# A change to a kernel

A Trainium2 kernel in raw Bass. Each change is traced through the code before it is run; then its result is given, and at the end why.

## The inputs

From the reference program:

~~~python
D_MODEL = 1024
BATCH = 1
SEQ = 256
DEPTH = 2
A_QK_DIM = 64
A_V_DIM = 2 * A_QK_DIM
A_WIDTH = D_MODEL // 2
A_HEADS = A_WIDTH // A_V_DIM
Q_BLOCK = 128
ROPE_THETA = 10000.0
POOL_WINDOWS = (2, 4, 8, 16)
B_WIDTH = D_MODEL // 2
POOL_GROUP = B_WIDTH // len(POOL_WINDOWS)
AB_IN = 3 * A_WIDTH + B_WIDTH
C_DIM = 128
C_HEADS = D_MODEL // C_DIM
C_IN = 4 * D_MODEL
CHUNK = 64
D_FF = ((8 * D_MODEL // 3 + 255) // 256) * 256
ALPHA = (2 * DEPTH) ** 0.25
BETA = (8 * DEPTH) ** -0.25
LN_EPS = 1e-5
N_AB = (DEPTH + 1) // 2
N_C = DEPTH // 2
kernel_name = "diffattn_pool_hgrn2_macaron_deepnorm"
_drawn_inputs = setup_inputs
def setup_inputs(seed: int = 0) -> dict:
    key = jax.random.key(seed)
    ks = jax.random.split(key, 20)
    def n(k, shape, s):
        return jax.random.normal(k, shape, jnp.float32) * s
    x = n(ks[0], (BATCH, SEQ, D_MODEL), 1.0)
    offsets = jax.random.randint(ks[1], (BATCH, 1), 0, 4096, dtype=jnp.int32)
    positions = offsets + jnp.arange(SEQ, dtype=jnp.int32)[None, :]
    return {
        "x": x,
        "positions": positions,
        "ln_gain": 1.0 + n(ks[2], (DEPTH, 3, D_MODEL), 0.05),
        "ln_bias": n(ks[3], (DEPTH, 3, D_MODEL), 0.02),
        "ffn1_w_in": n(ks[4], (DEPTH, D_MODEL, 2 * D_FF), D_MODEL ** -0.5),
        "ffn1_w_out": n(ks[5], (DEPTH, D_FF, D_MODEL), BETA * D_FF ** -0.5),
        "ffn2_w_in": n(ks[6], (DEPTH, D_MODEL, 2 * D_FF), D_MODEL ** -0.5),
        "ffn2_w_out": n(ks[7], (DEPTH, D_FF, D_MODEL), BETA * D_FF ** -0.5),
        "ab_w_in": n(ks[8], (N_AB, D_MODEL, AB_IN), D_MODEL ** -0.5),
        "ab_w_o": n(ks[9], (N_AB, A_WIDTH + B_WIDTH, D_MODEL), BETA * (A_WIDTH + B_WIDTH) ** -0.5),
        "diff_lambda": n(ks[10], (N_AB, 4, A_QK_DIM), 0.1),
        "diff_subln": 1.0 + n(ks[11], (N_AB, A_V_DIM), 0.05),
        "pool_w": n(ks[12], (N_AB, len(POOL_WINDOWS), POOL_GROUP, POOL_GROUP), POOL_GROUP ** -0.5),
        "pool_scale": 1.0 + n(ks[13], (N_AB, B_WIDTH), 0.1),
        "c_w_in": n(ks[14], (N_C, D_MODEL, C_IN), D_MODEL ** -0.5),
        "c_w_o": n(ks[15], (N_C, D_MODEL, D_MODEL), BETA * D_MODEL ** -0.5),
        "c_norm": 1.0 + n(ks[16], (N_C, C_DIM), 0.05),
        "hgrn_gamma": n(ks[17], (DEPTH, D_MODEL), 0.1),
    }
def setup_inputs(seed=0):
    import zlib
    import numpy as np
    out = dict(_drawn_inputs(seed))
    spreads = {}
    factors = {'diff_subln': 5.021, 'pool_scale': 2.676, 'c_norm': 5.266, 'hgrn_gamma': 8.0}
    for name, (base, spread) in spreads.items():
        noise = np.random.default_rng([zlib.crc32(name.encode()), seed]).standard_normal(out[name].shape)
        drawn = base * np.exp(spread * noise) if base else spread * noise
        out[name] = __import__('jax').numpy.asarray(drawn.astype(out[name].dtype))
    for name, factor in factors.items():
        out[name] = (out[name] * factor).astype(out[name].dtype)
    return out
~~~

## The kernel

This version passes the check below. Parts that the changes do not touch are left out, as marked.

~~~python
from contextlib import ExitStack
import concourse.bass as bass
from concourse import mybir
ALU = mybir.AluOpType
ACT = mybir.ActivationFunctionType
AX = mybir.AxisListType
F32 = mybir.dt.float32
F32R = mybir.dt.float32r
I32 = mybir.dt.int32
U8 = mybir.dt.uint8
P = 128
D = 1024
SEQ = 256
TT = SEQ // P
KB = D // P
# ... lines 16 to 23 left out
RAW = 3
RING = 6
# ... lines 26 to 32 left out
SM_SCALE = 64 ** -0.5
# ... lines 34 to 44 left out
def build(nc, x, positions, ln_gain, ln_bias, ffn1_w_in, ffn1_w_out, ffn2_w_in, ffn2_w_out, ab_w_in, ab_w_o,
          diff_lambda, diff_subln, pool_w, pool_scale, c_w_in, c_w_o, c_norm, hgrn_gamma, consts, out):
    with ExitStack() as ctx:
# ... lines 48 to 55 left out
        xT_hi = sb("xT_hi", [P, KB, SEQ], F32R)
# ... lines 57 to 60 left out
        ln_gb = sb("ln_gb", [P, 2, D])
# ... lines 62 to 78 left out
        ssq = sb("ssq", [P, 2, 8])
        kq_own = sb("kq_own", [P, 2, TT, 2])
        pos_i = sb("pos_i", [P, TT], I32)
        psum = ctx.enter_context(nc.psum_tensor("psum", [P, 8, 512], F32))
        bank = [psum[:, i] for i in (0, 1, 4, 5, 2, 3, 6, 7)]
        pair = [psum[:, 2 * i:2 * i + 2] for i in (0, 2, 1, 3)]
        Y = [bank[0:2], bank[2:4]]
        G = bank[4:6]
# ... lines 87 to 91 left out
        chunk_done = [sem(f"chunk_done{t}") for t in range(TT)]
        silu_ready, hid_ready, hidT_done, hidT_hi, hidT_lo = (
            sem("silu_ready"), sem("hid_ready"), sem("hidT_done"), sem("hidT_hi_ready"), sem("hidT_lo_ready"))
        y_done, var_ready, rstd_ready, x_ready = sem("y_done"), sem("var_ready"), sem("rstd_ready"), sem("x_ready")
# ... lines 96 to 98 left out
        S = {n: sem(n) for n in (
            "ab_tables_landed", "pool_tables_landed", "angles_ready", "sincos_ready", "lambda_products", "lambda_exps",
            "rope_done", "u_ready", "v_ready", "qkT_done", "qkT_ready",
            "scores_done", "maxima_ready", "probs_ready", "weights_ready", "weightsT_done", "weightsT_ready", "o_done",
# ... lines 103 to 118 stand in the diff
            if name in ORDER:
                phases[name] = at
                at += n
        N_UNITS = at
        AHEAD = 3
        FFN = {"F0": (0, ffn1_w_in, ffn1_w_out), "F1": (0, ffn2_w_in, ffn2_w_out),
# ... lines 125 to 130 left out
        CHUNKS_BEFORE, n = {}, 0
# ... lines 132 to 151 left out
        def region(a, *shape):
            n = 1
            for s in shape:
                n *= s
            v = arena[:, a:a + n]
            if len(shape) == 2:
                v = v.rearrange("p (a b) -> p a b", a=shape[0])
            if len(shape) == 3:
                v = v.rearrange("p (a b c) -> p a b c", a=shape[0], b=shape[1])
            return v
# ... lines 162 to 182 left out
        wts = [ln_gb[:, 0, 0:256].rearrange("p (h k) -> p h k", h=2),
               ln_gb[:, 0, 512:1024].rearrange("p (h k) -> p h k", h=2)]
        wT = [ln_gb[:, 1, 0:256].rearrange("p (h b f) -> p h b f", h=2, b=1),
              ln_gb[:, 1, 512:1024].rearrange("p (h b f) -> p h b f", h=2, b=2)]
        score = [pair[0][:, :, 0:2 * P].rearrange("p c (h k) -> p c h k", h=2),
                 pair[1].rearrange("p c (h k) -> p c h k", h=2)]
# ... lines 189 to 196 stand in the diff
        levels_both = psum[:, 4:8].rearrange("p (t b) f -> p t b f", b=2)
        state = region(6912, P)
        kq_tmp = region(8192, 2, P)
        klT = region(7040, P)
        o_hi_heads = region(7168, TT, 512)
        stage = region(4096, N_DECAY + NL, P)
        gam = region(1536, 2, D)
        lb_tmp = region(7168, D)
        o_half = [ffn_tok[:].rearrange("p a t f -> p (a t f)").rearrange("p (t f) -> p t f", t=TT), o_hi_heads]
        LV = [pair[1], pair[3]]
        Y_MIX = {"AB": [bank[4:6], bank[0:2]], "C": [bank[4:6], bank[2:4]]}
        @block.sync
        def _(sp):
            def load_gate_up(n, n_static, w, kh, c):
                load_halves(n, n_static, w, kh, 2, 0, c)
            def load_halves(n, n_static, w, kh, parts, g0, c):
                if not (type(n) is int and n < RAW):
                    sp.wait_ge(lo_ready, n - RAW + 1)
                dst = raw[:, n_static % RAW].rearrange("p (k g f) -> p k g f", k=4, g=2)
                src = w.rearrange("(k p) (g f) -> p k g f", p=P, g=parts)
                for g in range(2):
                    sp.dma_start(dst[:, :, g], src[:, 4 * kh:4 * kh + 4, g0 + g, bass.ds(c * FC, FC)]
                                 ).then_inc(raw_landed[n_static % RAW], 16)
# ... lines 220 to 224 left out
            for name in ORDER:
                s0 = phases[name]
                if name in FFN:
                    layer, w_in, w_out = FFN[name]
# ... lines 229 to 247 left out
                else:
                    w_in, w_out, order = ((ab_w_in[0], ab_w_o[0], AB_CHUNKS) if name == "AB"
                                          else (c_w_in[0], c_w_o[0], C_CHUNKS))
# ... lines 251 to 265 stand in the diff
                        load_rows(n, n, w_out, m)
            scaled = 4 * len(ORDER) - 4
            for t, parts in ((0, 2), (1, 4)):
                for cs in columns(parts):
                    scaled += 1
                    sp.wait_ge(x_ready, scaled)
# ... lines 272 to 274 left out
        def _(act):
            steps = [0]
            def step(ins):
                steps[0] += 1
                ins.then_inc(act_step, 1)
                act.wait_ge(act_step, steps[0])
            def split_hi(n, i=None):
                slot, use = n % RAW, n // RAW
                if n >= N_UNITS:
                    return
                if i is None:
                    act.wait_ge(raw_landed[slot], 32 * (use + 1))
                    if n >= RING:
                        used, value, _ = used_by[n - RING]
                        act.wait_ge(used, value)
                else:
                    used, value, per_iteration = used_by[n - RING]
                    act.wait_ge(raw_landed[slot], i * (32 * RING // RAW) + 32 * (use + 1))
                    act.wait_ge(used, i * per_iteration + value)
                nc.scalar.copy(w_hi[:, n % RING], raw[:, slot]).then_inc(hi_ready, 1)
            def xT_split(m, t):
                for h in range(2):
                    act.wait_ge(xT_done, 4 * m + 2 * t + h + 1)
                    nc.scalar.copy(xT_hi[:, 4 * h:4 * h + 4, t * P:(t + 1) * P],
                                   T[h].rearrange("p (k f) -> p k f", k=4)).then_inc(xT_hi_ready, 1)
            def ffn_silu(name, t, c, g):
                act.wait_ge(chunk_done[t], c + (CHUNKS_BEFORE[name] + 1))
                nc.scalar.activation(ffn_tok[:, 0, t], g[:, 0:FC], ACT.Silu).then_inc(silu_ready, 1)
# ... lines 303 to 351 left out
            def mix_ab(m):
# ... lines 353 to 362 left out
                for i in range(4):
                    act.wait_ge(S["qkT_done"], i + 1)
                    nc.scalar.activation((qT, kT)[i // 2][:, :, (i % 2) * P:(i % 2 + 1) * P],
                                         bank[i].rearrange("p (h f) -> p h f", h=4), ACT.Copy,
                                         scale=(SM_SCALE, 1.0)[i // 2]).then_inc(S["qkT_ready"], 1)
# ... lines 368 to 386 left out
                for g in range(4):
                    act.wait_ge(S["poolT_done"], g // 2 + 1)
                    nc.scalar.activation(xT_hi[:, 4 + g], bank[4 + g // 2][:, (g % 2) * SEQ:(g % 2 + 1) * SEQ],
                                         ACT.Copy, scale=cols[:, 2 + g:3 + g]).then_inc(S["poolT_hi"], 1)
# ... lines 391 to 396 left out
                for t in range(TT):
                    act.wait_ge(S["oT_done"], t + 1)
                    nc.scalar.activation(xT_hi[:, 0:4, t * P:(t + 1) * P],
                                         bank[2 + t].rearrange("p (h f) -> p h f", h=4),
                                         ACT.Copy, scale=cols[:, 0:1]).then_inc(S["oT_hi"], 1)
                split_hi(s0 + AHEAD + 11)
            def exps(it):
# ... lines 404 to 407 left out
                for c in range(2):
                    for h in range(2):
                        ins = nc.scalar.activation(probs[t][:, c, h], score[t][:, c, h], ACT.Exp,
                                                   bias=sm_max[:, t, c, h:h + 1],
                                                   accum_out=sm_sum[:, t, c, 2 * hp + h:2 * hp + h + 1])
                ins.then_inc(S["probs_ready"], 1)
            def u_copy(t):
                act.wait_ge(chunk_done[t], CHUNKS_BEFORE["AB"] + 4)
                nc.scalar.copy(u_tok[:, t], G[t]).then_inc(S["u_ready"], 1)
# ... lines 417 to 421 left out
            def squares(t):
                act.wait_ge(S["o_done"], t + 1)
                for h in range(HEADS_A):
                    col = 4 * t + h
                    ins = nc.scalar.activation(arena[:, 4096 + col * P:4096 + (col + 1) * P],
                                               T[t][:, h * P:(h + 1) * P], ACT.Square,
                                               accum_out=ssq[:, 0, col:col + 1])
# ... lines 429 to 493 stand in the diff
                step(nc.scalar.activation(logf, logf, ACT.Ln))
                if g >= 2:
                    act.wait_ge(S["exponents_done"], 4 * (g - 1))
                nc.scalar.copy(hT_hi[:, par].rearrange("p (t f) -> p t f", t=TT), logf).then_inc(S["logf_hi"], 1)
            def head_kqT(hd):
                act.wait_ge(S["kqT_done"], hd + 1)
                if hd >= 2:
# ... lines 501 to 510 stand in the diff
            def head_state(hd):
                act.wait_ge(S["klT_done"], hd + 1)
                nc.scalar.copy(klT, bank[0][:, 0:P]).then_inc(S["klT_ready"], 1)
                act.wait_ge(S["state_done"], hd + 1)
                nc.scalar.copy(state, bank[0][:, 0:P]).then_inc(S["state_ready"], 1)
            def head_squares(hd):
                act.wait_ge(S["head_done"], hd + 1)
                for t in range(TT):
# ... lines 519 to 524 stand in the diff
                                     scale=cols[:, 1:2]).then_inc(S["headT_hi"], 1)
            act.dma_start(ident[:], consts[:, C_ID:C_ID + P]).then_inc(const_landed, 16)
            act.dma_start(x_tok[:, 0], x[0, 0:P]).then_inc(x_landed[0], 16)
            split_hi(0)
            xT_split(0, 0)
# ... lines 530 to 539 left out
        def _(dve):
            steps = [0]
            def step(ins):
                steps[0] += 1
                ins.then_inc(dve_step, 1)
                dve.wait_ge(dve_step, steps[0])
            def split_lo(n, i=None):
                if n >= N_UNITS:
                    return
                dve.wait_ge(hi_ready, n + 1 if i is None else i * RING + (n + 1))
                nc.vector.tensor_tensor(w_lo[:, n % RING], raw[:, n % RAW], w_hi[:, n % RING].bitcast(F32),
                                        ALU.subtract).then_inc(lo_ready, 1)
            def xT_split(m, t):
                for h in range(2):
                    dve.wait_ge(xT_hi_ready, 4 * m + 2 * t + h + 1)
                    dst = (slice(None), slice(4 * h, 4 * h + 4), slice(t * P, (t + 1) * P))
                    nc.vector.tensor_tensor(xT_lo[dst], T[h].rearrange("p (k f) -> p k f", k=4),
                                            xT_hi[dst].bitcast(F32), ALU.subtract).then_inc(xT_lo_ready, 1)
# ... lines 558 to 589 left out
            def norm(name, t):
                norm_stats(name, t)
                norm_gain(name, t)
                norm_scale(name, t)
# ... lines 594 to 769 left out
            def weights(it):
                hp, t = it // 2, it % 2
                hs = slice(2 * hp, 2 * hp + 2)
# ... lines 773 to 791 left out
            def lower_bound_args():
# ... lines 793 to 796 left out
                nc.vector.tensor_tensor(g1, g1, lb_tmp, ALU.subtract).then_inc(S["bound_args"], 1)
            def lower_bound(part):
# ... lines 799 to 801 left out
                step(nc.vector.tensor_tensor(total, g0, g1, ALU.add))
                step(nc.vector.reciprocal(total, total))
                nc.vector.tensor_tensor(g0, total, g0, ALU.mult)
                step(nc.vector.tensor_tensor(g1, total, g1, ALU.mult))
            def mix_c(m):
# ... lines 807 to 872 stand in the diff
                nc.vector.tensor_tensor(lo, logf, hi.bitcast(F32), ALU.subtract).then_inc(S["logf_lo"], 1)
            def head_factors(hd):
                dve.wait_ge(S["kqT_ready"], hd + 1)
                dve.wait_ge(S["decays_ready"], 2 * hd + 1)
# ... lines 877 to 879 left out
                for l, half in enumerate(LEVELS):
                    if l == 3:
                        dve.wait_ge(S["decays_ready"], 2 * hd + 2)
# ... lines 883 to 888 left out
            def head_scores(hd):
                if hd:
                    dve.wait_ge(S["head_done"], hd)
# ... lines 892 to 900 left out
                for l, t in order:
# ... lines 902 to 905 left out
                    ins = nc.vector.copy_predicated(scT[:, t], level_mask[:, l],
                                                    levels_both[:, t, l // 4, (l % 4) * P:(l % 4 + 1) * P])
                    if l < NL - 1:
                        steps[0] += 1
                        written[t] = steps[0]
# ... lines 911 to 926 stand in the diff
                src = xT_hi[:, 2 * p:2 * p + 2].rearrange("p h f -> p (h f)")
                nc.vector.scalar_tensor_tensor(out=dst, in0=bank[0], scalar=cols[:, 1:2], in1=src.bitcast(F32),
                                               op0=ALU.mult, op1=ALU.subtract).then_inc(S["headT_lo"], 1)
            split_lo(0)
# ... lines 931 to 941 left out
        def _(pool):
            steps = [0]
            def step(ins):
                steps[0] += 1
                ins.then_inc(pool_step, 1)
                pool.wait_ge(pool_step, steps[0])
            step(nc.gpsimd.memset(mhalf[:], -0.5))
            def load_gb(n):
                l, j = divmod(n, 3)
                for a, src in enumerate((ln_gain, ln_bias)):
                    pool.dma_start(ln_gb[:, a], src[l, j:j + 1].to_broadcast([P, D])).then_inc(gb_landed, 16)
            def norm(n):
                for t in range(TT):
                    pool.wait_ge(var_ready, 2 * n + t + 1)
                    nc.gpsimd.tensor_tensor(rstd[:, t:t + 1], veps[:, t:t + 1], mhalf[:, 0:1], ALU.pow
                                            ).then_inc(rstd_ready, 1)
# ... lines 958 to 1004 left out
        def _(pe):
# ... lines 1006 to 1113 left out
            def mix_ab(m):
# ... lines 1115 to 1145 left out
                def out_rows(t, i, ks=(0, 1), hs=(0, 1)):
                    j = OUT_UNITS["AB"][i]
                    ts = slice(t * P, (t + 1) * P)
                    rows(u0 + i, None, t, lambda k: xT_hi[:, 2 * j + k, ts], lambda k: xT_lo[:, 2 * j + k, ts],
                         i == 0, i == 3, t == TT - 1, Y_MIX["AB"], ks, hs)
# ... lines 1151 to 1214 left out
                out_rows(1, 3, hs=(0,))
                if m + 1 < len(ORDER):
                    xT(m + 1, 0)
                out_rows(1, 3, hs=(1,))
# ... lines 1219 to 1291 stand in the diff
            def head_kqT(hd):
# ... lines 1293 to 1301 stand in the diff
                for a, src in enumerate((k_tok, q_tok)):
                    for t in range(TT):
                        ins = nc.tensor.transpose(bank[0][:, (2 * a + t) * P:(2 * a + t + 1) * P], src[:, t, hs],
                                                  ident[:])
                ins.then_inc(S["kqT_done"], 1)
            def head_exponents(hd):
                g, hs = hd // 2, slice((hd % 2) * P, (hd % 2 + 1) * P)
                pe.wait_ge(S["logf_lo"], g + 1)
# ... lines 1310 to 1317 stand in the diff
                        nc.tensor.matmul(dst, hi[:, t, hs], rhs, start=True, stop=False)
# ... lines 1319 to 1325 stand in the diff
                        if (t, l) == (0, 3):
                            pe.wait_ge(S["factors_ready"], 2 * hd + 2)
                        ins = nc.tensor.matmul(LV[t][:, l // 4, (l % 4) * P:(l % 4 + 1) * P],
# ... lines 1329 to 1356 stand in the diff
                    for t in range(TT):
                        ins = nc.tensor.transpose(bank[0][:, (2 * h + t) * P:(2 * h + t + 1) * P],
                                                  o_half[hh // 4][:, t, (hh % 4) * P:(hh % 4 + 1) * P], ident[:])
                ins.then_inc(S["headT_done"], 1)
# ... lines 1361 to 1385 left out
    for half in LEVELS:
# ... lines 1387 to 1412 left out
~~~

## The check

Each version is built for the chip and then run in the instruction-level simulator with its race detector on. The run must end, and the outputs must be finite and agree with the reference within bounds. A version can fail by a data race, a semaphore race, a deadlock, NaN or inf, wrong values, a read of memory that it has not written, or a refusal by the build. The simulator fills memory that was never written with NaN and refuses most reads of bytes that still belong to an earlier tile.

## Change 1, to the kernel above

~~~diff
--- before.py
+++ after.py
@@ -103,16 +103,20 @@
             "eps_ready", "o_squares", "o_rms", "o_ready", "oT_done", "oT_hi", "oT_lo",
             "dT_done", "dT_ready", "poolT_done", "poolT_hi", "poolT_lo",
             "c_tables_landed", "gamma_landed", "bound_args", "bound_exps", "bound_ready",
-            "qf_sigmoids", "q_ready", "f_ready", "logf_hi", "logf_lo", "val_ready", "gate_sigmoid", "gate_ready",
+            "qf_sigmoids", "q_ready", "f_ready", "logf_hi", "logf_lo", "val_ready", "gate_ready",
             "kqT_done", "kqT_ready", "exponents_done", "decays_ready", "factors_ready",
             "levels_done", "head_scores_ready", "klT_done", "klT_ready", "state_done", "state_ready",
-            "head_done", "head_squares", "head_rms", "head_ready", "headT_done", "headT_hi", "headT_lo")}
+            "head_done", "head_squares", "head_rms", "head_ready", "head_gated", "headT_done", "headT_hi",
+            "headT_lo")}
         FFN_UNITS = 3 * NC
         AB_CHUNKS = (0, 1, 2, 3)
         OUT_UNITS = {"AB": (2, 3, 0, 1), "C": (0, 1, 2, 3)}
         GROUPS = 4
-        SLOTS = [((0, 0), (1, 0), (0, 1), (1, 1))] + [((0, 0), (0, 1), (1, 0), (1, 1))] * (GROUPS - 1)
-        C_CHUNKS = tuple((g, j) for g in range(GROUPS) for j in range(2))
+        C_CHUNKS = (("qf", 0), ("v", 0), ("qf", 1), ("qf", 2), ("v", 1), ("qf", 3), ("gate", 0), ("gate", 1))
+        C_COLUMN = {"v": 4, "gate": 6}
+        HALVES = range(8, 4 * len(C_CHUNKS))
+        KQT_AT = {9: 1, 13: 2, 14: 3, 17: 4, 20: 5, 25: 6, 26: 7}
+        GROUP_AT = {11: (1, 0), 12: (1, 1), 15: (2, 0), 17: (2, 1), 23: (3, 0), 24: (3, 1)}
         phases, at = {}, 0
         for name, n in (("F0", FFN_UNITS), ("AB", 2 * len(AB_CHUNKS) + 4), ("F1", FFN_UNITS), ("F2", FFN_UNITS),
                         ("C", 2 * len(C_CHUNKS) + 4), ("F3", FFN_UNITS)):
@@ -189,8 +193,8 @@
         qf = region(0, TT, 2, 256)
         q_tok, logf = qf[:, :, 0], qf[:, :, 1]
         k_tok = region(1024, TT, 256)
-        val = region(1536, 2, TT, 256)
-        gate = region(2560, 2, TT, 256)
+        val = [region(1536, TT, 512), region(2560, TT, 512)]
+        gate = [region(1536, TT, 512), region(0, TT, 512)]
         kqT = region(3584, 2, 4, P)
         fac = region(4608, NL + 1, TT, P)
         scT = region(6656, TT, P)
@@ -251,15 +255,16 @@
                     for j, c in enumerate(order):
                         for kh in range(2):
                             n = s0 + 2 * j + kh
-                            if name == "C":
-                                load_halves(n, n, w_in, kh, 4, 2 * c[1], c[0])
+                            if name == "C" and c[0] == "qf":
+                                load_halves(n, n, w_in, kh, 4, 0, c[1])
                                 continue
+                            first = (c if name == "AB" else C_COLUMN[c[0]] + c[1]) * 512
                             sp.wait_ge(lo_ready, n - RAW + 1)
                             for k in range(0, 4, 2):
                                 sp.dma_start(
                                     raw[:, n % RAW, k * 512:(k + 2) * 512].rearrange("p (k f) -> p k f", k=2),
                                     w_in.rearrange("(k p) f -> p k f", p=P)[:, 4 * kh + k:4 * kh + k + 2,
-                                                                            c * 512:(c + 1) * 512]
+                                                                            first:first + 512]
                                 ).then_inc(raw_landed[n % RAW], 16)
                     for i, m in enumerate(OUT_UNITS[name]):
                         n = s0 + 2 * len(order) + i
@@ -429,65 +434,82 @@
                 ins.then_inc(S["o_squares"], 1)
             def mix_c(m):
                 s0 = phases["C"]
-                k = CHUNKS_BEFORE["C"]
                 xT_split(m, 0)
-                for g in range(GROUPS):
-                    par = g % 2
-                    for slot, (j, t) in enumerate(SLOTS[g]):
-                        split_hi(s0 + AHEAD + 4 * g + slot)
-                        if g == 0 and slot == 0:
-                            xT_split(m, 1)
-                        if g == 0 and slot == 3:
-                            log_decay(g)
-                            head_kqT(0)
-                        act.wait_ge(chunk_done[t], k + 2 * g + j + 1)
-                        src = G[j] if g == 0 else G[t]
-                        if j == 0:
-                            if g:
-                                act.wait_ge(S["kqT_done"], 2 * g)
-                                act.wait_ge(S["logf_lo"], g)
-                            nc.scalar.activation(qf[:, t], src.rearrange("p (a f) -> p a f", a=2), ACT.Sigmoid
-                                                 ).then_inc(S["qf_sigmoids"], 1)
-                        else:
-                            if g == 0:
-                                act.wait_ge(S["bound_ready"], 1)
-                            if g >= 2:
-                                act.wait_ge(S["head_ready"], 4 * (g - 1))
-                            nc.scalar.copy(val[:, par, t], src[:, 0:256]).then_inc(S["val_ready"], 1)
-                            nc.scalar.activation(gate[:, par, t], src[:, 256:512], ACT.Sigmoid
-                                                 ).then_inc(S["gate_sigmoid"], 1)
-                        hd = (4 * g + slot - 3) // 2
-                        if hd < 0:
-                            continue
-                        if hd == 6:
+                split_hi(s0 + AHEAD)
+                xT_split(m, 1)
+                sigmoids(0, 0, G[0])
+                split_hi(s0 + AHEAD + 1)
+                act.wait_ge(S["bound_ready"], 1)
+                value(0, 0, G[1])
+                split_hi(s0 + AHEAD + 2)
+                sigmoids(0, 1, G[0])
+                split_hi(s0 + AHEAD + 3)
+                log_decay(0)
+                head_kqT(0)
+                for half in HALVES:
+                    hd, phase = divmod(half - HALVES[0], 3)
+                    t_ended = half // 2 % 2 ^ 1
+                    kind, c = C_CHUNKS[(half - 1) // 4]
+                    evacuates = half % 2 == 0
+                    early = kind == "v" or phase
+                    if half == 18:
+                        log_decay(2)
+                    if evacuates and kind == "qf" and phase == 1:
+                        sigmoids(c, t_ended, G[t_ended])
+                    if half % 2 == 0:
+                        split_hi(s0 + AHEAD + half // 2)
+                    if evacuates and early and not (kind == "qf" and phase == 1):
+                        evacuate(kind, c, t_ended)
+                    if half in KQT_AT:
+                        head_kqT(KQT_AT[half])
+                    if phase == 0:
+                        head_exp(hd)
+                        if evacuates and not early:
+                            evacuate(kind, c, t_ended)
+                        if hd:
+                            head_squares(hd - 1)
+                    elif phase == 1:
+                        if hd:
+                            head_norm(hd - 1)
+                        if hd == 7:
                             oT_split(0)
-                            head_squares(5)
+                    else:
+                        if hd == 7:
                             oT_split(1)
-                            head_exp(6)
-                            head_kqT(7)
-                        elif slot % 2:
-                            head_exp(hd)
-                            if hd:
-                                head_squares(hd - 1)
-                            if hd % 2 == 0:
-                                head_kqT(hd + 1)
-                        else:
-                            if hd % 2:
-                                head_kqT(hd + 1)
-                            head_state(hd)
-                            if slot == 2:
-                                log_decay(g)
+                        head_state(hd)
+                        if hd in (1, 5):
+                            log_decay(hd // 2 + 1)
+                evacuate("gate", 1, 1)
+                head_squares(7)
+                split_hi(s0 + AHEAD + 16)
+                head_norm(7)
                 oT_split(2)
-                head_state(6)
-                split_hi(s0 + AHEAD + 16)
                 split_hi(s0 + AHEAD + 17)
-                head_exp(7)
-                head_squares(6)
+                oT_split(3)
                 split_hi(s0 + AHEAD + 18)
-                head_state(7)
-                head_squares(7)
-                oT_split(3)
                 split_hi(s0 + AHEAD + 19)
+            def chunk_landed(i, t):
+                act.wait_ge(chunk_done[t], CHUNKS_BEFORE["C"] + i + 1)
+            def sigmoids(g, t, src):
+                chunk_landed(C_CHUNKS.index(("qf", g)), t)
+                if g:
+                    act.wait_ge(S["kqT_done"], 2 * g)
+                    act.wait_ge(S["logf_lo"], g)
+                nc.scalar.activation(qf[:, t], src.rearrange("p (a f) -> p a f", a=2), ACT.Sigmoid
+                                     ).then_inc(S["qf_sigmoids"], 1)
+            def value(v, t, src):
+                chunk_landed(C_CHUNKS.index(("v", v)), t)
+                nc.scalar.copy(val[v][:, t], src).then_inc(S["val_ready"], 1)
+            def gates(i, t, src):
+                chunk_landed(C_CHUNKS.index(("gate", i)), t)
+                if i == 0:
+                    act.wait_ge(S["head_done"], 4)
+                else:
+                    act.wait_ge(S["kqT_done"], 8)
+                    act.wait_ge(S["logf_lo"], GROUPS)
+                nc.scalar.activation(gate[i][:, t], src, ACT.Silu).then_inc(S["gate_ready"], 1)
+            def evacuate(kind, c, t):
+                {"qf": sigmoids, "v": value, "gate": gates}[kind](c, t, G[t])
             def log_decay(g):
                 par = g % 2
                 act.wait_ge(S["f_ready"], 2 * g + 2)
@@ -501,10 +523,10 @@
                     act.wait_ge(S["levels_done"], 2 * hd - 2)
                 nc.scalar.copy(kqT[:, hd % 2].rearrange("p a f -> p (a f)"), bank[0]).then_inc(S["kqT_ready"], 1)
             def head_exp(hd):
-                act.wait_ge(S["exponents_done"], 2 * hd + 2)
                 if hd:
                     act.wait_ge(S["head_done"], hd)
                 for b in range(2):
+                    act.wait_ge(S["exponents_done"], 2 * hd + b + 1)
                     nc.scalar.activation(fac[:, 4 * b:4 * b + 4].rearrange("p l t f -> p t l f"),
                                          levels_both[:, :, b].rearrange("p t (l f) -> p t l f", l=4), ACT.Exp
                                          ).then_inc(S["decays_ready"], 1)
@@ -519,6 +541,13 @@
                     col = 2 * (hd % 2) + t
                     nc.scalar.activation(bank[1][:, (2 + t) * P:(3 + t) * P], bank[1][:, t * P:(t + 1) * P],
                                          ACT.Square, accum_out=ssq[:, 0, col:col + 1]).then_inc(S["head_squares"], 1)
+            def head_norm(hd):
+                act.wait_ge(S["head_rms"], hd + 1)
+                for t in range(TT):
+                    col = 2 * (hd % 2) + t
+                    nc.scalar.activation(o_half[hd // 4][:, t, (hd % 4) * P:(hd % 4 + 1) * P],
+                                         bank[1][:, t * P:(t + 1) * P], ACT.Copy, scale=ssq[:, 1, col:col + 1]
+                                         ).then_inc(S["head_ready"], 1)
             def oT_split(p):
                 act.wait_ge(S["headT_done"], p + 1)
                 nc.scalar.activation(xT_hi[:, 2 * p:2 * p + 2].rearrange("p h f -> p (h f)"), bank[0], ACT.Copy,
@@ -807,66 +836,68 @@
                 s0 = phases["C"]
                 xT_split(m, 0)
                 norm(ORDER[m - 1], 1)
-                for g in range(GROUPS):
-                    par = g % 2
-                    for slot, (j, t) in enumerate(SLOTS[g]):
-                        if slot == 3 and g:
-                            logf_split(g)
-                        split_lo(s0 + AHEAD + 4 * g + slot)
-                        src = G[j] if g == 0 else G[t]
-                        if g == 0 and slot == 0:
-                            dve.wait_ge(x_ready, 4 * m)
-                            nc.vector.tensor_copy(ln_gb[:], gam).then_inc(S["bound_ready"], 1)
-                            xT_split(m, 1)
-                            dve.wait_ge(S["bound_ready"], 1)
-                        if slot == 3 and g == 0:
-                            logf_split(g)
-                        if j == 0:
-                            gs = slice(g * 256, (g + 1) * 256)
-                            rest, lb, f = ln_gb[:, 0, gs], ln_gb[:, 1, gs], logf[:, t]
-                            dve.wait_ge(S["qf_sigmoids"], 2 * g + t + 1)
-                            nc.vector.tensor_tensor(q_tok[:, t], q_tok[:, t], src[:, 0:256], ALU.mult
-                                                    ).then_inc(S["q_ready"], 1)
-                            step(nc.vector.tensor_tensor(f, f, rest, ALU.mult))
-                            step(nc.vector.tensor_tensor(k_tok[:, t], rest, f, ALU.subtract))
-                            nc.vector.scalar_tensor_tensor(out=f, in0=f, scalar=1e-18, in1=lb,
-                                                           op0=ALU.max, op1=ALU.add).then_inc(S["f_ready"], 1)
-                            for h in range(2):
-                                hs = slice(h * P, (h + 1) * P)
-                                ins = nc.vector.tensor_tensor_reduce(
-                                    out=kq_tmp[:, h], in0=k_tok[:, t, hs], in1=q_tok[:, t, hs], scale=1.0, scalar=0.0,
-                                    op0=ALU.mult, op1=ALU.add, accum_out=kq_own[:, par, t, h:h + 1])
-                            step(ins)
-                        else:
-                            dve.wait_ge(S["gate_sigmoid"], 2 * g + t + 1)
-                            nc.vector.tensor_tensor(gate[:, par, t], gate[:, par, t], src[:, 256:512], ALU.mult
-                                                    ).then_inc(S["gate_ready"], 1)
-                        hd = (4 * g + slot - 3) // 2
-                        if hd < 0:
-                            continue
+                split_lo(s0 + AHEAD)
+                dve.wait_ge(x_ready, 4 * m)
+                nc.vector.tensor_copy(ln_gb[:], gam).then_inc(S["bound_ready"], 1)
+                xT_split(m, 1)
+                dve.wait_ge(S["bound_ready"], 1)
+                queries_decays(0, 0, G[0])
+                split_lo(s0 + AHEAD + 1)
+                split_lo(s0 + AHEAD + 2)
+                queries_decays(0, 1, G[0])
+                split_lo(s0 + AHEAD + 3)
+                logf_split(0)
+                for half in HALVES:
+                    hd, phase = divmod(half - HALVES[0], 3)
+                    if half % 2 == 0:
+                        split_lo(s0 + AHEAD + half // 2)
+                    if half in GROUP_AT:
+                        g, t = GROUP_AT[half]
+                        queries_decays(g, t, G[t])
+                    if half == 18:
+                        logf_split(2)
+                    if phase == 0:
+                        if hd == 7:
+                            head_gate(0, 1, 0, 4)
+                        head_factors(hd)
+                    elif phase == 1:
                         if hd == 6:
+                            head_gate(0, 0, 0, 4)
+                        if hd == 7:
                             oT_split(0)
-                            head_out(5)
+                    else:
+                        if hd == 7:
                             oT_split(1)
-                            head_factors(6)
-                        elif slot % 2:
-                            head_factors(hd)
-                            if hd:
-                                head_out(hd - 1)
-                        else:
-                            head_scores(hd)
+                        head_scores(hd)
+                        if hd in (1, 5):
+                            logf_split(hd // 2 + 1)
+                head_gate(1, 0, 0, 2)
+                head_gate(1, 1, 0, 2)
+                head_gate(1, 0, 2, 4)
+                head_gate(1, 1, 2, 4)
                 oT_split(2)
-                head_scores(6)
                 split_lo(s0 + AHEAD + 16)
+                oT_split(3)
                 split_lo(s0 + AHEAD + 17)
-                head_factors(7)
-                head_out(6)
-                head_scores(7)
+                norm("C", 0)
                 split_lo(s0 + AHEAD + 18)
-                head_out(7)
-                oT_split(3)
                 split_lo(s0 + AHEAD + 19)
-                norm("C", 0)
+            def queries_decays(g, t, src):
+                gs = slice(g * 256, (g + 1) * 256)
+                rest, lb, f = ln_gb[:, 0, gs], ln_gb[:, 1, gs], logf[:, t]
+                dve.wait_ge(S["qf_sigmoids"], 2 * g + t + 1)
+                nc.vector.tensor_tensor(q_tok[:, t], q_tok[:, t], src[:, 0:256], ALU.mult
+                                        ).then_inc(S["q_ready"], 1)
+                step(nc.vector.tensor_tensor(f, f, rest, ALU.mult))
+                step(nc.vector.tensor_tensor(k_tok[:, t], rest, f, ALU.subtract))
+                nc.vector.scalar_tensor_tensor(out=f, in0=f, scalar=1e-18, in1=lb,
+                                               op0=ALU.max, op1=ALU.add).then_inc(S["f_ready"], 1)
+                for h in range(2):
+                    hs = slice(h * P, (h + 1) * P)
+                    ins = nc.vector.tensor_tensor_reduce(
+                        out=kq_tmp[:, h], in0=k_tok[:, t, hs], in1=q_tok[:, t, hs], scale=1.0, scalar=0.0,
+                        op0=ALU.mult, op1=ALU.add, accum_out=kq_own[:, g % 2, t, h:h + 1])
+                step(ins)
             def logf_split(g):
                 hi, lo = (a[:, g % 2].rearrange("p (t f) -> p t f", t=TT) for a in (hT_hi, hT_lo))
                 dve.wait_ge(S["logf_hi"], g + 1)
@@ -911,16 +942,12 @@
                         ins.then_inc(dve_step, 1)
                     else:
                         ins.then_inc(S["head_scores_ready"], 1)
-            def head_out(hd):
-                g = hd // 2
-                dve.wait_ge(S["head_rms"], hd + 1)
-                dve.wait_ge(S["gate_ready"], 2 * g + 2)
-                for t in range(TT):
-                    col = 2 * (hd % 2) + t
-                    nc.vector.scalar_tensor_tensor(
-                        out=o_half[hd // 4][:, t, (hd % 4) * P:(hd % 4 + 1) * P], in0=bank[1][:, t * P:(t + 1) * P],
-                        scalar=ssq[:, 1, col:col + 1], in1=gate[:, g % 2, t, (hd % 2) * P:(hd % 2 + 1) * P],
-                        op0=ALU.mult, op1=ALU.mult).then_inc(S["head_ready"], 1)
+            def head_gate(i, t, h0, h1):
+                dve.wait_ge(S["gate_ready"], 2 * i + t + 1)
+                dve.wait_ge(S["head_ready"], 2 * (4 * i + h1 - 1) + t + 1)
+                o, hs = o_half[i], slice(h0 * P, h1 * P)
+                nc.vector.tensor_tensor(o[:, t, hs], o[:, t, hs], gate[i][:, t, hs], ALU.mult
+                                        ).then_inc(S["head_gated"], 1)
             def oT_split(p):
                 dve.wait_ge(S["headT_hi"], p + 1)
                 dst = xT_lo[:, 2 * p:2 * p + 2].rearrange("p h f -> p (h f)")
@@ -1219,73 +1246,62 @@
             def mix_c(m):
                 s0 = phases["C"]
                 first_chunks(m, s0)
-                for g in range(GROUPS):
-                    for slot, (j, t) in enumerate(SLOTS[g]):
-                        if g == 0:
-                            if t == 0:
-                                continue
-                            if j == 0:
-                                pe.wait_ge(S["q_ready"], 1)
-                                pe.wait_ge(S["qf_sigmoids"], 1)
-                                project(s0, None, 1, G[0])
-                            else:
-                                pe.wait_ge(S["gate_ready"], 1)
-                                project(s0 + 2, None, 1, G[1], FIRST)
-                                head_kqT(0)
-                                project(s0 + 2, None, 1, G[1], SECOND)
-                        else:
-                            if g == 1 and j == 0 and t == 0:
-                                pe.wait_ge(S["q_ready"], 2)
-                                pe.wait_ge(S["qf_sigmoids"], 2)
-                            elif j == 0:
-                                pe.wait_ge(S["gate_ready"], 2 * (g - 1) + t + 1)
-                            else:
-                                pe.wait_ge(S["q_ready"], 2 * g + t + 1)
-                                pe.wait_ge(S["qf_sigmoids"], 2 * g + t + 1)
-                            project(s0 + 2 * (2 * g + j), None, t, G[t])
-                        hd = (4 * g + slot - 3) // 2
-                        if hd < 0:
-                            continue
-                        if hd == 6:
+                pe.wait_ge(S["q_ready"], 1)
+                pe.wait_ge(S["qf_sigmoids"], 1)
+                project(s0, None, 1, G[0])
+                pe.wait_ge(S["val_ready"], 1)
+                project(s0 + 2, None, 1, G[1], FIRST)
+                head_kqT(0)
+                project(s0 + 2, None, 1, G[1], SECOND)
+                for half in HALVES:
+                    hd, phase = divmod(half - HALVES[0], 3)
+                    c, t = half // 4, half // 2 % 2
+                    if half in KQT_AT:
+                        head_kqT(KQT_AT[half])
+                    if phase == 0:
+                        if hd:
+                            head_outputs(hd - 1)
+                        head_exponents(hd)
+                    elif phase == 1:
+                        if hd == 7:
                             head_oT(0)
-                            head_outputs(5)
-                            head_exponents(6)
-                        elif slot % 2:
-                            if hd:
-                                head_outputs(hd - 1)
-                            head_exponents(hd)
-                            if hd % 2 == 0:
-                                head_kqT(hd + 1)
-                        else:
-                            if hd % 2:
-                                head_kqT(hd + 1)
-                            head_levels(hd)
+                    else:
+                        if hd == 7:
+                            head_oT(1)
+                        head_levels(hd)
+                    if half % 2 == 0:
+                        bank_read(c, t)
+                    project(s0 + 2 * c, None, t, G[t], (FIRST, SECOND)[half % 2])
                 u0 = s0 + 2 * len(C_CHUNKS)
-                head_oT(1)
+                head_outputs(7)
                 out_rows(u0, 0, 0)
-                head_kqT(7)
+                head_oT(2)
                 out_rows(u0, 0, 1)
-                head_oT(2)
-                head_levels(6)
+                head_oT(3)
                 out_rows(u0, 0, 2)
-                head_outputs(6)
-                head_exponents(7)
-                head_levels(7)
-                head_outputs(7)
-                out_rows(u0, 1, 0)
-                out_rows(u0, 1, 1, (0,))
-                head_oT(3)
-                out_rows(u0, 1, 1, (1,))
                 out_rows(u0, 0, 3)
-                out_rows(u0, 1, 2)
+                for j in range(3):
+                    out_rows(u0, 1, j)
                 out_rows(u0, 1, 3, hs=(0,))
                 if m + 1 < len(ORDER):
                     xT(m + 1, 0)
                 out_rows(u0, 1, 3, hs=(1,))
+            def bank_read(c, t):
+                if c == 2:
+                    kind, i, t_before = (("qf", 0, 1), ("v", 0, 1))[t]
+                else:
+                    (kind, i), t_before = C_CHUNKS[c - 1], t
+                if kind == "qf":
+                    pe.wait_ge(S["q_ready"], 2 * i + t_before + 1)
+                    pe.wait_ge(S["qf_sigmoids"], 2 * i + t_before + 1)
+                elif kind == "v":
+                    pe.wait_ge(S["val_ready"], 2 * i + t_before + 1)
+                else:
+                    pe.wait_ge(S["gate_ready"], 2 * i + t_before + 1)
             def out_rows(u0, t, j, ks=(0, 1), hs=(0, 1)):
                 pe.wait_ge(S["headT_lo"], j + 1)
                 if t == 0 and j == 0:
-                    pe.wait_ge(S["gate_ready"], 2 * GROUPS)
+                    pe.wait_ge(S["gate_ready"], 4)
                 ts = slice(t * P, (t + 1) * P)
                 rows(u0 + j, None, t, lambda k: xT_hi[:, 2 * j + k, ts], lambda k: xT_lo[:, 2 * j + k, ts],
                      j == 0, j == 3, t == TT - 1, Y_MIX["C"], ks, hs)
@@ -1293,9 +1309,7 @@
                 g, hs = hd // 2, slice((hd % 2) * P, (hd % 2 + 1) * P)
                 pe.wait_ge(S["q_ready"], 2 * g + 2)
                 pe.wait_ge(S["f_ready"], 2 * g + 2)
-                if hd == 7:
-                    pe.wait_ge(S["headT_lo"], 2)
-                elif hd >= 2:
+                if hd >= 2:
                     pe.wait_ge(S["state_ready"], hd - 1)
                 elif hd == 1:
                     pe.wait_ge(S["kqT_ready"], 1)
@@ -1310,8 +1324,8 @@
                 if hd:
                     pe.wait_ge(S["head_scores_ready"], 2 * hd)
                 hi, lo = (h[:, g % 2].rearrange("p (t f) -> p t f", t=TT) for h in (hT_hi, hT_lo))
-                for t in range(TT):
-                    for b, d0, d1 in (((0, 0, 4), (1, 4, 8)) if t == 0 else ((0, 8, 9), (0, 1, 4), (1, 4, 8))):
+                for b, parts in ((0, ((0, 0, 4), (1, 8, 9), (1, 1, 4))), (1, ((0, 4, 8), (1, 4, 8)))):
+                    for t, d0, d1 in parts:
                         c0 = P if (d0, d1) == (1, 4) else 0
                         dst = LV[t][:, b, c0:c0 + (d1 - d0) * P]
                         rhs = decay[:, d0:d1].rearrange("p l f -> p (l f)")
@@ -1319,7 +1333,7 @@
                         ins = nc.tensor.matmul(dst, lo[:, t, hs], rhs, start=False, stop=True)
                     ins.then_inc(S["exponents_done"], 1)
             def head_levels(hd):
-                g, hs = hd // 2, slice((hd % 2) * P, (hd % 2 + 1) * P)
+                hs = slice((hd % 4) * P, (hd % 4 + 1) * P)
                 pe.wait_ge(S["factors_ready"], 2 * hd + 1)
                 for t in range(TT):
                     for l in range(NL):
@@ -1329,28 +1343,31 @@
                                                fac[:, 1 + l, t], fac[:, 1 + l, t], start=True, stop=True)
                     ins.then_inc(S["levels_done"], 1)
                     if t == 0:
-                        last_read, count = {6: (S["headT_lo"], 3), 7: (S["state_ready"], 7)}.get(
-                            hd, (S["kqT_ready"], hd + 2))
-                        pe.wait_ge(last_read, count)
+                        if hd == 7:
+                            pe.wait_ge(S["headT_lo"], 2)
+                        else:
+                            pe.wait_ge(S["kqT_ready"], hd + 2)
                         nc.tensor.transpose(bank[0][:, 0:P], fac[:, 0, 0], ident[:]).then_inc(S["klT_done"], 1)
                 pe.wait_ge(S["klT_ready"], hd + 1)
-                pe.wait_ge(S["val_ready"], 2 * g + 2)
-                nc.tensor.matmul(bank[0][:, 0:P], klT, val[:, g % 2, 0, hs], start=True, stop=True
+                pe.wait_ge(S["val_ready"], 2 * (hd // 4) + 1)
+                nc.tensor.matmul(bank[0][:, 0:P], klT, val[hd // 4][:, 0, hs], start=True, stop=True
                                  ).then_inc(S["state_done"], 1)
             def head_outputs(hd):
-                g, hs = hd // 2, slice((hd % 2) * P, (hd % 2 + 1) * P)
+                hs = slice((hd % 4) * P, (hd % 4 + 1) * P)
                 pe.wait_ge(S["state_ready"], hd + 1)
                 pe.wait_ge(S["head_scores_ready"], 2 * hd + 2)
                 if hd:
                     pe.wait_ge(S["head_ready"], 2 * hd)
-                nc.tensor.matmul(bank[1][:, 0:P], scT[:, 0], val[:, g % 2, 0, hs], start=True, stop=True)
-                nc.tensor.matmul(bank[1][:, P:2 * P], scT[:, 1], val[:, g % 2, 1, hs], start=True, stop=False)
+                pe.wait_ge(S["val_ready"], 2 * (hd // 4) + 2)
+                v = val[hd // 4]
+                nc.tensor.matmul(bank[1][:, 0:P], scT[:, 0], v[:, 0, hs], start=True, stop=True)
+                nc.tensor.matmul(bank[1][:, P:2 * P], scT[:, 1], v[:, 1, hs], start=True, stop=False)
                 nc.tensor.matmul(bank[1][:, P:2 * P], fac[:, 0, 1], state, start=False, stop=True
                                  ).then_inc(S["head_done"], 1)
             def head_oT(p):
-                pe.wait_ge(S["head_ready"], 4 * p + 4)
-                last_read, count = ((S["state_ready"], 6), (S["headT_lo"], 1), (S["kqT_ready"], 8),
-                                    (S["state_ready"], 8))[p]
+                pe.wait_ge(S["head_gated"], (2, 2, 4, 6)[p])
+                last_read, count = ((S["state_ready"], 7), (S["headT_lo"], 1), (S["state_ready"], 8),
+                                    (S["headT_lo"], 3))[p]
                 pe.wait_ge(last_read, count)
                 for h in range(2):
                     hh = 2 * p + h
~~~

### Trace

Step 1. The hunks in order.
- Names: `gate_sigmoid` is removed and `head_gated` added. `SLOTS` gives way to `C_CHUNKS` (qf0, v0, qf1, qf2, v1, qf3, gate0, gate1), `HALVES` = 8..31, `KQT_AT` and `GROUP_AT`.
- Regions: `val` = arena 1536 and 2560; `gate` = 1536 and 0 (over `val[0]` and over `qf`).
- SP: v and gate load 512 straight columns.
- ACT: `mix_c` is rewritten, gates use Silu, `head_exp` waits per b, and `head_norm` writes `o_half`.
- DVE: `queries_decays`; `head_gate` replaces `head_out`.
- PE: `mix_c` runs by halves, with `bank_read`, a new exponent order and new waits in `head_levels`, `head_outputs` and `head_oT`.

Step 2. Are the weight columns right? v0 starts at 4*512 = 2048 and gate1 at 7*512 = 3584, ending at 4096 = C_IN. qf chunk g takes columns g*256 of the first two 1024-wide parts through `load_halves(n, n, w_in, kh, 4, 0, c[1])`. Each unit issues two DMAs of 16, which matches `32 * (use + 1)`. The columns are correct.

Step 3. Does `gate[0]` overwrite a live `val[0]`? `gates(0, t)` waits `S["head_done"], 4`, the last matmul of `head_outputs(3)`, and heads 0-3 are the only users of `val[0]`. The Trainium skill's TensorE page says matmuls complete in program order, so the earlier `klT` products are covered too. `gate[1]` covers 0..1023, exactly `qf`. Its waits are `kqT_done` 8 and `logf_lo` 4; `logf_split(3)` (half 25) follows `queries_decays(3, 1)` (half 24), whose `step(ins)` ends its reads. `val[0]` over `gam` is closed by `act.wait_ge(S["bound_ready"], 1)`.

Step 4. Are the projection banks evacuated in time?
- Half 8 (c 2, t 0) waits `q_ready` 2 for `G[0]`; half 10 waits `val_ready` 2 for `G[1]`.
- Half 16 (c 4, t 0) waits `q_ready` 5, supplied by DVE at half 15.
- Half 28 (c 7, t 0) waits `gate_ready` 1, supplied by ACT at half 26.
- Half 30 waits `gate_ready` 2, supplied by ACT at half 28.

ACT's names agree: at half 10, `(half - 1) // 4` = 2 and `t_ended` = 0, so qf1 t 0 comes from `G[0]`; at half 30 it is gate1 t 0. `out_rows` waits `gate_ready` 4.

Step 5. Does splitting the exponents by b cause a bank conflict? b 0 fills psum banks 4 and 6, b 1 fills 5 and 7. ACT reads b 0 after `2 * hd + 1` while PE writes 5 and 7, so the banks differ. The column ranges equal the old ones, and each start/stop group closes before the next in its bank.

Step 6. Could `kqT` or `bank[0]` deadlock? First trips: `head_kqT(1)` at half 9, `head_levels(0)` at 10 wanting `kqT_ready` 2. Middle: half 17 `head_kqT(4)` wants `q_ready` 6 (DVE half 17, from ACT sigmoids at 16) and `state_ready` 3 (ACT 16); `head_levels(3)` at 19 wants `kqT_ready` 5. Late: half 26 `head_kqT(7)` wants `state_ready` 6, given at 25, and `head_levels(6)` at 28 wants `kqT_ready` 8. Every supplier comes earlier. ACT's copy of head hd waits `levels_done` 2*hd-2, which protects the two `kqT` slots.

Step 7. Are the `head_gate` counts right? `head_gate(0,0,0,4)` at half 27 wants `gate_ready` 1 and `head_ready` 2*3+0+1 = 7. `(0,1)` at half 29 wants 2 and 8. The group-1 calls want `head_ready` 11, 12, 15 and 16. `head_oT` wants `head_gated` 2, 2, 4, 6, each covering the heads transposed. The new normalisation reads `bank[1]`, and PE's next write waits `head_ready` 2*hd. The counts agree.

Step 8. What does moving `head_oT(0)` do to the transposed activations? The old PE code reached it when `(4 * g + slot - 3) // 2` was 6: first at g 3, slot 3, after `project(s0 + 2 * (2 * g + j), None, t, G[t])`, the last projection. In the new loop, half 30 gives hd = 22 // 3 = 7, phase 1, c = 7, t = 15 % 2 = 1. PE issues `head_oT(0)`, then `bank_read(7, 1)`, then `project(s0 + 14, None, 1, G[1], FIRST)`; half 31 issues `head_oT(1)`, `head_levels(7)`, then the SECOND part.

Step 9. Who writes the projection's source meanwhile? ACT at half 30 runs `evacuate("gate", 1, 0)`, `head_norm(6)` and `oT_split(0)`. The last waits only `S["headT_done"], p + 1` = 1, then writes `xT_hi[:, 2 * p:2 * p + 2]`: blocks 0 and 1, all 256 columns. DVE's `oT_split(0)` writes `xT_lo[:, 0:2]` after `headT_hi` 1. `xT_split(m, 1)` filled columns 128..255 of these same buffers with phase C's input, which chunk 7 at t = 1 contracts over all eight blocks.

Step 10. Does another wait order them? `headT_done` rises on the transpose, before the t = 1 projection. ACT's gate1 t 0 evacuation waits `chunk_done[0]`, which speaks only for t 0. Gate1 t 1 is first waited in `evacuate("gate", 1, 1)`, after the loop. PE's `gate_ready` 2 does not hold ACT. The bodies of `project`, FIRST and SECOND are left out; however they divide k, both parts come after `head_oT(0)`, so blocks 0 and 1 are read after the transpose that frees the writer. At half 31 it grows worse: `head_levels(7)` waits `headT_lo` 2, so both splits must have finished before the SECOND part reads. If SECOND is k 4..7, as the two weight units suggest, the unordered reads are those of half 30, touching blocks 0-3 while ACT and DVE overwrite 0-3. Nothing closes this.

Step 11. Remaining places. `out_rows` at the tail: `headT_lo` 1..4 come in PE's order, and `split_lo(s0 + AHEAD + 16)` supplies unit s0+19 before `norm("C", 0)`. ACT's last `split_hi` wants unit s0+16, finished by `out_rows(u0, 1, 0)`. No cycle is seen. The Pool lines are left out.

Step 12. Weighing. Layout, counts and queue order hold on the printed lines. The early `head_oT(0)` lets `oT_split` overwrite `xT_hi` and `xT_lo` while chunk gate1, t = 1, still has to read them, with no semaphore between. Wrong values would follow, but the race detector should speak first. The forecast is a data race on `xT_hi` near half 30 of phase C.

Verdict before the run: it fails with a data race (chance of passing: 6 in 100).

### Result

The version failed with a data race.

~~~text
RaceCondition: Single-core race (core 0)
WRITE(xT_hi) without proper synchronization with prior op READ(xT_hi) which is PE instruction #3563, but this WRITE is only synchronized with PE instructions through #3561.
Prior Instruction I-5927 :  PE Matmult out=[dt.float32@psum_set+1536:[[4096, 128], [1, 512]]] in=[dt.float32r@w_lo_set+10240:[[12288, 128], [1, 512]], dt.float32r@xT_hi_set+128:[[2048, 128], [1, 128]]] start_tensor_calc=False stop_tensor_calc=False tile_size=(128, 128) tile_position=(0, 0) 
Current Instruction I-1484 : ACT Activation wait:S[headT_done]>=1 out=[dt.float32r@xT_hi_set:[[2048, 128], [1, 512]]] in=[dt.float32@psum_set:[[4096, 128], [1, 512]], 0, dt.float32@cols_set+1:[[8, 128], [1, 1]], 0] func=ActivationFunctionType.Copy  update:S[headT_hi]++1
~~~

## Trying a fix

Steps 8 to 10 found this fault. PE #3563 reads block 0 at `xT_hi_set+128`, the t = 1 tokens, into psum bank 3, `G[1]`. ACT's 512-column Copy in `oT_split(0)` follows only `S[headT_done]>=1`, covering PE through #3561. `head_oT(0)` and `head_oT(1)` must follow the last projection.

~~~diff
--- before.py
+++ after.py
@@ -472,16 +472,14 @@
                         if hd:
                             head_norm(hd - 1)
-                        if hd == 7:
-                            oT_split(0)
                     else:
-                        if hd == 7:
-                            oT_split(1)
                         head_state(hd)
                         if hd in (1, 5):
                             log_decay(hd // 2 + 1)
                 evacuate("gate", 1, 1)
+                oT_split(0)
                 head_squares(7)
                 split_hi(s0 + AHEAD + 16)
                 head_norm(7)
+                oT_split(1)
                 oT_split(2)
                 split_hi(s0 + AHEAD + 17)
@@ -864,9 +862,5 @@
                         if hd == 6:
                             head_gate(0, 0, 0, 4)
-                        if hd == 7:
-                            oT_split(0)
                     else:
-                        if hd == 7:
-                            oT_split(1)
                         head_scores(hd)
                         if hd in (1, 5):
@@ -874,6 +868,8 @@
                 head_gate(1, 0, 0, 2)
                 head_gate(1, 1, 0, 2)
+                oT_split(0)
                 head_gate(1, 0, 2, 4)
                 head_gate(1, 1, 2, 4)
+                oT_split(1)
                 oT_split(2)
                 split_lo(s0 + AHEAD + 16)
@@ -1263,10 +1259,5 @@
                             head_outputs(hd - 1)
                         head_exponents(hd)
-                    elif phase == 1:
-                        if hd == 7:
-                            head_oT(0)
-                    else:
-                        if hd == 7:
-                            head_oT(1)
+                    elif phase == 2:
                         head_levels(hd)
                     if half % 2 == 0:
@@ -1274,5 +1265,7 @@
                     project(s0 + 2 * c, None, t, G[t], (FIRST, SECOND)[half % 2])
                 u0 = s0 + 2 * len(C_CHUNKS)
+                head_oT(0)
                 head_outputs(7)
+                head_oT(1)
                 out_rows(u0, 0, 0)
                 head_oT(2)
@@ -1345,5 +1338,5 @@
                     if t == 0:
                         if hd == 7:
-                            pe.wait_ge(S["headT_lo"], 2)
+                            pe.wait_ge(S["state_ready"], 7)
                         else:
                             pe.wait_ge(S["kqT_ready"], hd + 2)
@@ -1367,5 +1360,5 @@
             def head_oT(p):
                 pe.wait_ge(S["head_gated"], (2, 2, 4, 6)[p])
-                last_read, count = ((S["state_ready"], 7), (S["headT_lo"], 1), (S["state_ready"], 8),
+                last_read, count = ((S["state_ready"], 8), (S["headT_lo"], 1), (S["headT_lo"], 2),
                                     (S["headT_lo"], 3))[p]
                 pe.wait_ge(last_read, count)
~~~

Every `headT_done` now follows the last projection in PE's order, so both splits write after its reads. `bank[0]` passes from head 6's state to head 7's, then through the four transposes, under `state_ready` 7 and 8 and `headT_lo` 1 to 3. The tail's queues show no cycle: `oT_split(0)` needs nothing from head 7's normalisation, and `head_gated` keeps its order. The main risk is a second fault in the rewritten head loop or in left-out lines. Chance of passing: 84 in 100.

The patched version passed the check.

The pass confirms that with both early `head_oT` calls and their splits behind the loop the race is gone; the patched version was not run on a chip. The race is cured and the change kept. "must follow the last projection" is stronger than shown: `oT_split(0)` must follow the reads of blocks 0 and 1, and `oT_split(1)` those of blocks 2 and 3. `head_oT(1)` already stood after FIRST, so whether it had to move at all depends on what SECOND reads, and `project`'s body is left out. Given up is the early place of those transposes and splits inside halves 30 and 31. None of the three changed `bank[0]` waits, in `head_levels(7)`, `head_oT(0)` and `head_oT(2)`, was tested alone.

## Why change 1 failed

A semaphore raised by an earlier PE instruction does not cover a later PE read; the code and the message give that rule. Before the change, `head_oT(0)` came after the last projection in PE's queue, so `headT_done` covered its reads: the PSUM page says that matmuls start and complete in program order.

A chip is exposed too: the overview page calls engines independent, ordered only through semaphores. Wrong values there are not run.

The trace in hindsight. Steps 8 to 10 decided it and name the reported cause.

Step 10 is false in one place, "touching blocks 0-3 while ACT and DVE overwrite 0-3". Only the reads of blocks 0 and 1 are unordered there: `head_oT(1)` follows FIRST on PE, so `headT_done` 2 covers FIRST's reads of 2 and 3. The printed order of `head_oT(1)` refutes it. "At half 31 it grows worse" rests on the omitted body of `project`. The patched version overwrites no block before SECOND, so its pass does not settle what SECOND reads.

Step 12's "Wrong values would follow" is not run. The message does not test step 5's conclusion. The pass supports the counts of steps 4, 6 and 7 where the patched version keeps those lines.

To carry over. When a stage that overwrites a shared operand buffer is moved earlier among PE instructions, list every PE read of those blocks' old contents that now comes later, and check that some wait of the writer, direct or through another engine, covers the last of them.
